# A change to a kernel

A Trainium2 kernel in Tile. Each change is traced through the code before it is run; then its result is given, and at the end why.

## The inputs

From the reference program:

~~~python
D_MODEL = 1024
BATCH = 1
SEQ = 256
DEPTH = 2
N_MEM = 256
HEAD_DIM = 64
ROT_DIM = HEAD_DIM // 4
ROPE_THETA = 500000.0
EPS = 1e-6
NEG_INF = -1e30
N_MIXERS = 3
A_HEADS = D_MODEL // HEAD_DIM
A_WIDTH = A_HEADS * HEAD_DIM
A_PATTERNS = ((128, 1), (512, 4), (2048, 16))
A_BLOCK = 64
B_HEADS = D_MODEL // (2 * HEAD_DIM)
B_WIDTH = B_HEADS * 2 * HEAD_DIM
B_QBLOCK = 128
C_HEADS = D_MODEL // HEAD_DIM
C_KV_HEADS = max(1, C_HEADS // 8)
C_GROUP = C_HEADS // C_KV_HEADS
C_Q_WIDTH = C_HEADS * HEAD_DIM
C_KV_WIDTH = C_KV_HEADS * HEAD_DIM
C_RADIUS = 128
C_BLOCK = 128
X_HEADS = 4
X_HEAD_DIM = D_MODEL // X_HEADS
_FF_RAW = -(-8 * D_MODEL // 3)
D_FF = -(-_FF_RAW // 256) * 256
N_A = len(range(0, DEPTH, N_MIXERS))
N_B = len(range(1, DEPTH, N_MIXERS))
N_C = len(range(2, DEPTH, N_MIXERS))
N_META = 16
DN_HEADS = 4
DN_DK = 128
DN_DV = 128
DN_KEY = DN_HEADS * DN_DK
DN_VAL = DN_HEADS * DN_DV
CONV_W = 4
CHUNK = 64
SA_HEADS = 8
SA_DH = 64
SA_W = SA_HEADS * SA_DH
def setup_inputs(seed=0):
    out = dict(first_inputs(seed))
    for name, value in second_inputs(seed + 1).items():
        if name != "x":
            out[name + "_2"] = value
    return out
def setup_inputs(seed=0):
    import zlib
    import numpy as np
    out = dict(_drawn_inputs(seed))
    spreads = {}
    factors = {'b_lam_q1': 5.668, 'dn_norm_g_2': 6.242, 'b_grp_2': 8.0, 'b_rtr_2': 4.083}
    for name, (base, spread) in spreads.items():
        noise = np.random.default_rng([zlib.crc32(name.encode()), seed]).standard_normal(out[name].shape)
        drawn = base * np.exp(spread * noise) if base else spread * noise
        out[name] = __import__('jax').numpy.asarray(drawn.astype(out[name].dtype))
    for name, factor in factors.items():
        out[name] = (out[name] * factor).astype(out[name].dtype)
    return out
~~~

## The kernel

This version passes the check below. Parts that the changes do not touch are left out, as marked.

~~~python
import contextlib
import itertools
import math
import numpy as np
import concourse.bass as bass
from concourse import mybir
F32 = mybir.dt.float32
F32R = mybir.dt.float32r
BF16 = mybir.dt.bfloat16
I32 = mybir.dt.int32
AF = mybir.ActivationFunctionType
ALU = mybir.AluOpType
AX = mybir.AxisListType
PSUM = bass.MemoryType.PSUM
D = 1024
S = 256
# ... lines 17 to 22 left out
def bcast_dram(ap, parts=128):
# ... lines 24 to 42 left out
        self.tc, self.nc, self.I = tc, nc, I
# ... lines 44 to 53 left out
    def turn(self, out, x, ident):
        self.nc.tensor.transpose(out, x, ident)
# ... lines 56 to 58 left out
    def copy(self, out, in_, scale=None):
# ... lines 60 to 74 left out
            x = self.act.tile([128, 2 * n, 512], F32R, name="hi" + tag, tag=tag)
            out += [x[:, 2 * i:2 * i + 2, :] for i in range(n)]
        return out
    def split(self, src, shape, g=None, hi=None):
# ... lines 79 to 81 left out
        lo = self.spl.tile(shape, F32R, name="wlo", tag="wlo")
# ... lines 83 to 96 left out
    def parts(self, w, c0, n, g=None, held=()):
        his = self.held(held if HELD else ())
        wv = w.rearrange("(k p) f -> p k f", p=128)
        got = {}
        def part(q):
            if q not in got:
                b = slice(2 * q, 2 * q + 2)
                raw = self.raw.tile([128, 2, n], F32, name="raw", tag="raw")
                self.nc.sync.dma_start(raw, wv[:, b, c0:c0 + n])
                got[q] = self.split(raw, [128, 2, n], None if g is None else g[:, b], his[q] if his else None)
            return got[q]
        return part
    def quarter(self, part, q, KB, ps, xh, xl):
        hi, lo = part(q)
# ... lines 111 to 115 left out
        part = self.parts(w, c0, n, g)
# ... lines 117 to 127 left out
        parts = [self.parts(w, c0, n, g, () if i else held) for i, c0 in enumerate(cs)]
# ... lines 129 to 150 left out
        nc.scalar.activation(junk, x, AF.Square, accum_out=ss)
# ... lines 152 to 154 left out
        hi = self.xp.tile([128, 8, 128], F32R, name="xTh", tag="xTh")
        lo = self.xp.tile([128, 8, 128], F32R, name="xTl", tag="xTl")
# ... lines 157 to 179 left out
        g = self.scr.tile([128, D], F32, name="gb", tag="gb", bufs=1)
# ... lines 181 to 188 left out
        nc.scalar.activation(junk, y, AF.Square, accum_out=st["ss"][:, half:half + 1])
# ... lines 190 to 200 left out
        st = [{}, {}]
# ... lines 202 to 223 left out
    nc, I = c.nc, c.I
    pos_i = c.cst.tile([128, 2], I32, name="pos_i")
    pos = c.cst.tile([128, 2], F32, name="pos")
# ... lines 227 to 260 left out
    tmp = c.cst.tile([128, 2, 8], F32, name="rtmp")
# ... lines 262 to 270 left out
    sh = [128, 8, 8]
# ... lines 272 to 306 left out
    st = {}
# ... lines 308 to 342 left out
    def turn(u, st):
        pt = c.pa.tile([128, 4, 128], F32, name="psP", tag="a")
        for i in range(2):
            for kt in range(2):
                c.turn(pt[:, 2 * i + kt, :], st["P"][:, i, kt * 128:(kt + 1) * 128], c.ident)
        st["PT"] = c.scr.tile([128, 4, 128], F32, name="PT", tag="PT", bufs=3)
        c.copy(st["PT"], pt)
# ... lines 350 to 373 left out
    nc, I = c.nc, c.I
    lam_init = 0.8 - 0.6 * math.exp(-0.3 * 1)
    lv = c.act.tile([128, 4, 64], F32, name="lv", tag="o0")
    for i, nm in enumerate(("b_lam_q1", "b_lam_k1", "b_lam_q2", "b_lam_k2")):
# ... lines 378 to 418 left out
    def turn(u, st):
        pt = c.pa.tile([128, 4, 128], F32, name="psP", tag="a")
        for i in range(2):
            for kt in range(2):
                c.turn(pt[:, 2 * i + kt, :], st["P"][:, i, kt * 128:(kt + 1) * 128], c.ident)
        st["PT"] = c.scr.tile([128, 4, 128], F32, name="PT", tag="PT", bufs=3)
        c.copy(st["PT"], pt)
# ... lines 426 to 450 left out
    nc, I = c.nc, c.I
# ... lines 452 to 476 left out
def cross(c, i, kv, gpost):
    nc, I = c.nc, c.I
# ... lines 479 to 482 left out
        tmp = c.scr.tile([128, 512], F32, name="qtmp", tag="qtmp", bufs=2)
        c.copy(tmp, ps, scale=r16[t])
# ... lines 485 to 488 left out
    def scores(u, st):
        t, hp = u
        P = st["P"] = c.scr.tile([128, 2, S], F32, name="P", tag="P", bufs=3)
# ... lines 492 to 499 left out
        nc.vector.tensor_reduce(m, ps, axis=AX.X, op=ALU.max, negate=True)
# ... lines 501 to 503 left out
    def turn(u, st):
        pt = c.pa.tile([128, 4, 128], F32, name="psP", tag="a")
        for j in range(2):
            for kt in range(2):
                c.turn(pt[:, 2 * j + kt, :], st["P"][:, j, kt * 128:(kt + 1) * 128], c.ident)
        st["PT"] = c.scr.tile([128, 4, 128], F32, name="PT", tag="PT", bufs=3)
        c.copy(st["PT"], pt)
# ... lines 511 to 525 left out
def ffn(c, i, gpost):
    nc, I = c.nc, c.I
# ... lines 528 to 532 left out
    NJ = DFF // 256
    post = [{}, {}]
    def down(js, hTs):
        ws = []
        for j in js:
            ws.append([])
            for half in range(2):
                raw = c.raw.tile([128, 2, 512], F32, name="raw", tag="raw")
                nc.sync.dma_start(raw, wd[:, 2 * j:2 * j + 2, half * 512:(half + 1) * 512])
                ws[-1].append(c.split(raw, [128, 2, 512]))
        last = js[-1] == NJ - 1
        order = [(half, t) for half in range(2) for t in range(2)]
        if last:
            order = [(half, t) for t in range(2) for half in range(2)]
        for half, t in order:
            for j, w, hT in zip(js, ws, hTs):
                for b in range(2):
                    c.mm3(ys[t][half], hT[0][:, b, t * 128:(t + 1) * 128], hT[1][:, b, t * 128:(t + 1) * 128],
                          w[half][0][:, b, :], w[half][1][:, b, :], j == 0 and b == 0, j == NJ - 1 and b == 1)
            if last:
                with c.tc.high_priority(PRIO):
                    c.post_half(ys[t][half], gpost, post[t], half)
                    if half:
                        c.post_end(t, post[t])
    def quarters(j, held=()):
        his = c.held(held if HELD else ())
        got = {}
        def part(q):
            if q not in got:
                b = slice(2 * q, 2 * q + 2)
                raw = c.raw.tile([128, 2, 512], F32, name="raw", tag="raw")
                nc.sync.dma_start(raw[:, :, 0:256], wgu[:, b, j * 256:(j + 1) * 256])
                nc.sync.dma_start(raw[:, :, 256:512], wgu[:, b, DFF + j * 256:DFF + (j + 1) * 256])
                got[q] = c.split(raw, [128, 2, 512], gin[:, b], his[q] if his else None)
            return got[q]
        return part
    def up(j, gu, part, q, t):
        c.quarter(part, q, 8, gu[t], *xT[t])
    def act(gu):
        hh = c.scr.tile([128, 2, 256], F32, name="hh", tag="P", bufs=3)
        for t in range(2):
            sg = c.scr.tile([128, 256], F32, name="sg", tag="sg", bufs=2)
            nc.scalar.activation(sg, gu[t][:, 0:256], AF.Silu, scale=rs[t])
            nc.vector.scalar_tensor_tensor(hh[:, t, :], gu[t][:, 256:512], rs[t], sg, op0=ALU.mult, op1=ALU.mult)
        pt = c.pa.tile([128, 2, S], F32, name="psh", tag="a")
        for t in range(2):
            for b in range(2):
                c.turn(pt[:, b, t * 128:(t + 1) * 128], hh[:, t, b * 128:(b + 1) * 128], c.ident)
        hTh = c.scr.tile([128, 2, S], F32R, name="hTh", tag="PT", bufs=3)
        hTl = c.scr.tile([128, 2, S], F32R, name="hTl", tag="hTl", bufs=2)
        nc.scalar.copy(hTh, pt)
        nc.vector.tensor_sub(hTl, pt, hTh.bitcast(F32))
        return hTh, hTl
    hTs = {}
    first = [[None, None] for _ in range(2)]
    parts = [quarters(0, ("qT", "kT")), quarters(1, ("mkT", "mv0", "mv1"))]
    for t, q in staggered(8):
        j, q = q // 4, q % 4
        if q == 0:
            first[j][t] = c.pa.tile([128, 512], F32, name="psgu", tag="a")
# ... lines 593 to 596 left out
    for j in range(2, NJ):
        gu = [c.pa.tile([128, 512], F32, name="psgu", tag="a") for _ in range(2)]
        part = quarters(j)
# ... lines 600 to 606 left out
def block1(c, dump=None):
    tc, nc, I = c.tc, c.nc, c.I
    with (
        tc.tile_pool(name="xp", bufs=4) as xp,
        tc.tile_pool(name="scr", bufs=2) as scr, tc.tile_pool(name="pa", bufs=4, space=PSUM) as pa,
        tc.tile_pool(name="py", bufs=4, space=PSUM) as py, tc.tile_pool(name="c1", bufs=1) as cst,
    ):
        c.xp, c.scr, c.pa, c.py, c.cst = xp, scr, pa, py, cst
# ... lines 615 to 620 left out
        for n, nm in enumerate(("mem_pre_g", "mem_kv_g", "ffn_pre_g")):
# ... lines 622 to 650 left out
def consts():
    i = np.arange(S)
    d = np.abs(i[:, None] - i[None, :])
    cnt = (d <= 64).astype(np.int32) + ((d % 4 == 0) & (d <= 256)) + ((d % 16 == 0) & (d <= 1024))
    lnc = np.where(cnt > 0, np.log(np.maximum(cnt, 1)), NEG).astype(np.float32)
    inv = (np.float32(500000.0) ** (-np.arange(0, 16, 2, dtype=np.float32) / 16)).astype(np.float32)
    return {"k_lnc": lnc, "k_invf": np.tile(inv, (128, 1)).astype(np.float32), "k_ident": np.eye(128, dtype=np.float32)}
NM = 16
W = S + NM
# ... lines 660 to 666 left out
def consts2(extra=None):
    p = np.arange(128)[:, None]
    j, i64 = p % 64, np.arange(64)[None, :]
    parts = {}
# ... lines 671 to 692 left out
class Area:
# ... lines 694 to 702 left out
    def at(self, o, shape):
        n = int(np.prod(shape[1:]))
        a, t = next((a, t) for a, b, t in self.t if a <= o < b)
        x = t[0:shape[0], o - a:o - a + n]
        return x if len(shape) == 2 else x.rearrange("p (a b) -> p a b", b=shape[2])
    def get(self, tag, shape):
        o, size, n = self.PLACES[tag]
        i = self.n.get(tag, 0)
# ... lines 711 to 717 stand in the diff
        self.G = 4 * len(tiles)
        self.parts = bases[-1] + n
        self.t0, self.t1 = tiles[0], tiles[-1] + 1
    def groups(self):
        for ti, t in enumerate(self.tiles):
# ... lines 723 to 728 left out
class Mixer2:
    def __init__(self, c, l, last):
        self.c, self.l, self.last = c, l, last
        self.k = c.k
        self.have = set()
        self.tiles = [0, 1] if last else [0, 1, 2]
# ... lines 735 to 738 left out
        while not all(n in self.have for n in names):
            yield WAIT
    def plan(self):
        out = [("small", 0, self.ev_small)]
        where = {"k": (512, self.ev_conv), "q": (0, self.ev_conv), "v": (1024, self.ev_conv),
                 "iq": (3592, self.ev_rope), "sq": (2056, self.ev_rope), "sk": (2568, self.ev_rope),
                 "sv": (3080, self.ev_copy), "z": (1536, self.ev_copy)}
        for nm in ORDER:
# ... lines 747 to 749 left out
    def wsplit(self, src):
        c, nc = self.c, self.c.nc
        hi = c.spl.tile([128, 8, 128], F32R, name="whi", tag="whi")
        lo = c.spl.tile([128, 8, 128], F32R, name="wlo", tag="wlo")
# ... lines 754 to 775 left out
    def projections(self):
# ... lines 777 to 783 left out
        for i, (nm, c0, ev) in enumerate(plan):
            split(i)
            hi, lo = splits.pop(i)
# ... lines 787 to 812 left out
        nc.scalar.activation(o, ps, AF.Copy, scale=cw[:, 36 + blk:37 + blk])
# ... lines 814 to 832 left out
        nc.scalar.activation(x, ps, AF.Copy, scale=1.0 if nm == "sk" else 0.125)
# ... lines 834 to 852 left out
        self.gates = c.gates[:, :, self.l, :]
# ... lines 854 to 884 left out
        for B in (BX, BM):
# ... lines 886 to 888 left out
                nc.tensor.matmul(pg[b:b + n, 0, B.t0:B.t1, :], k("U")[b:b + n, 0:n], g, start=True, stop=True)
# ... lines 890 to 893 left out
        for B in (BX, BM):
# ... lines 895 to 909 left out
        for B in (BX, BM):
# ... lines 911 to 932 left out
    def mat(self, B, tag="mat"):
        c, sh = self.c, [B.parts, B.G, B.n]
        if B is BX:
            return c.ar.get(tag + "64", sh)
        return c.mat.tile(sh, F32, name=tag + "16", tag=tag, bufs=8 if tag == "mat" else 1)
# ... lines 938 to 964 left out
        n, G, P = B.n, B.G, B.parts
        gv = lambda v: v[0:P, B.t0:B.t1, :].rearrange("p t h -> p (t h)")[:, :, None].to_broadcast([P, G, n])
        I64 = k("I64")[0:P, None, 0:n].to_broadcast([P, G, n])
# ... lines 968 to 980 left out
        n, G, P = B.n, B.G, B.parts
        FL = yield from self.factors(B, pool)
        bc = lambda m: m[0:P, None, 0:n].to_broadcast([P, G, n])
# ... lines 984 to 989 left out
        TT, T = self.mat(B), self.mat(B)
        nc.vector.tensor_mul(TT, LT, bc(k("L1")))
        nc.vector.tensor_sub(TT, bc(k("I64")), TT)
# ... lines 993 to 1000 left out
            nc.tensor.matmul(pt[b:b + n, g, :], TT[b:b + n, g, :], k("I64")[b:b + n, 0:n],
                             start=True, stop=True, skip_group_check=True)
# ... lines 1003 to 1034 left out
        n, G, P = B.n, B.G, B.parts
# ... lines 1036 to 1045 left out
        n, G = B.n, B.G
# ... lines 1047 to 1069 left out
        sc = c.sm.tile([128, 2, 3, 4], F32, name="ksc", tag="ksc")
# ... lines 1071 to 1184 left out
            on = c.tmp.tile([128, 4, 128], F32, name="on", tag="t2")
# ... lines 1186 to 1227 left out
    def index(self, t):
        c, nc, k = self.c, self.c.nc, self.k
        nk = NM + 128 * (t + 1)
        c0 = COL[t][0]
        acc = c.ar.get("acc", [128, W])
        for b in range(4):
            pss = [c.pB.tile([128, W], F32, name="psi", tag="a") for _ in range(2)]
            for j in range(2):
                nc.tensor.matmul(pss[j][:, 0:nk], self.iqT[64 * j:64 * j + 64, b, c0:c0 + 128],
                                 self.ikT[64 * j:64 * j + 64, 0:nk], start=True, stop=True)
            for j in range(2):
                h = 2 * b + j
                r = c.ar.get("rel", [128, W])
                nc.scalar.activation(r[:, 0:nk], pss[j][:, 0:nk], AF.Relu)
                if h == 0:
                    nc.vector.tensor_scalar(acc[:, 0:nk], r[:, 0:nk], self.iw[:, t, 0:1], None, op0=ALU.mult)
                else:
                    nc.vector.scalar_tensor_tensor(acc[:, 0:nk], r[:, 0:nk], self.iw[:, t, h:h + 1], acc[:, 0:nk],
                                                   op0=ALU.mult, op1=ALU.add)
            yield
        nc.vector.tensor_add(acc[:, nk - 128:nk], acc[:, nk - 128:nk], k("caus"))
        m8 = c.sm.tile([128, 8], F32, name="m8", tag="m8", bufs=2)
        for i in range(8):
            nc.vector.max(m8, acc[:, 0:nk])
            nc.vector.match_replace(out=acc[:, 0:nk], in_to_replace=m8, in_values=acc[:, 0:nk], imm_value=-3e38)
            if i % 2:
                yield
        nc.vector.tensor_scalar(acc[:, 0:nk], acc[:, 0:nk], -2e38, NEG, op0=ALU.is_gt, op1=ALU.mult)
        nc.vector.tensor_add(acc[:, nk - 128:nk], acc[:, nk - 128:nk], k("caus"))
        return acc
# ... lines 1258 to 1261 left out
        mx = c.sm.tile([128, 8], F32, name="dmx", tag="dmx", bufs=2)
# ... lines 1263 to 1322 left out
    def attend_meta(self):
        c, nc, k = self.c, self.c.nc, self.k
        sh = [NM, 4, NM]
        den = c.sm.tile([128, 8], F32, name="dden", tag="dden", bufs=2)
        mx = c.sm.tile([128, 8], F32, name="dmx", tag="dmx", bufs=2)
        Pm = c.tmp.tile([128, 8, NM], F32, name="Pm", tag="Pm", bufs=2)
        hv = lambda x, j: x[0:NM].rearrange("p (b j) -> p j b", j=2)[:, j, :]
        for j in range(2):
# ... lines 1331 to 1334 left out
            P = Pm[0:NM].rearrange("p (b j) k -> p j b k", j=2)[:, j]
# ... lines 1336 to 1345 left out
    def transposed(self):
# ... lines 1347 to 1350 left out
        for t in (0, 1, 2) if self.l else (0, 2, 1):
# ... lines 1352 to 1355 left out
            for k0 in ((0,) if t == 2 else (0, 4)):
# ... lines 1357 to 1361 left out
                hi, lo = (x[:, k0:k0 + kn, c0:c0 + n] for x in c.xT)
                nc.scalar.copy(hi, ps)
                nc.vector.tensor_sub(lo, ps, hi.bitcast(F32))
    def transposed_side(self):
# ... lines 1366 to 1374 left out
        hi, lo = (x[:, :, 0:NM] for x in c.xT)
# ... lines 1376 to 1422 left out
    def w_mms(self, ps, t, kb0, hi, lo):
        c0, n = COL[t]
        for j in range(2):
            kb = kb0 + j
            self.c.mm3(ps[0:n], self.mixT[0][:, kb, c0:c0 + n], self.mixT[1][:, kb, c0:c0 + n], hi[:, j, :], lo[:, j, :],
                       kb == 4, kb == 3)
    def w_first(self):
# ... lines 1430 to 1432 left out
        for half in range(2):
            yield from self.need("kv")
            parts = self.w_slab(half, 1)
# ... lines 1436 to 1443 left out
    def out(self):
# ... lines 1445 to 1447 left out
        hT = [c.big.tile([128, 4, W], F32, name="zT"), c.big.tile([128, 3, 512], F32, name="vb")]
        hT[1] = hT[1].rearrange("p t e -> p (t e)")[:, 0:4 * W].rearrange("p (k w) -> p k w", w=W)
        c.ahead(False)
        order, pl = [2, 0, 1] if 2 in self.tiles else [0, 1], {}
        for half in range(2):
            parts = slabs[half]
            ws = {}
# ... lines 1455 to 1476 left out
        self.c, self.st, self.small = c, {}, small
    def rows(self, which, l, g, b):
        nc, I = self.c.nc, self.c.I
# ... lines 1480 to 1498 left out
        self.c.nc.scalar.activation(h, h, AF.Identity, scale=r[0:n, 1:2], bias=r[0:n, 2:3])
# ... lines 1500 to 1513 left out
        st = self.st[2] = self.small.tile([128, 2, 6], F32, name="lst", tag="lst", bufs=3)
# ... lines 1515 to 1528 left out
def setup2(c, per):
# ... lines 1530 to 1534 left out
    c.ones = per.tile([128, 128], F32, name="ones")
    nc.vector.memset(c.ones, 1.0)
    c.ar = Area(per)
def setup2_rows(c, per):
# ... lines 1539 to 1541 left out
    c.gates = per.tile([128, 2, 2, 4], F32, name="gates")
    for l in range(2):
        nc.sync.dma_start(c.crow[49 * l:49 * l + 48, :], c.I["conv_w_2"][l].rearrange("w (b p) -> (w b) p", p=128))
        nc.sync.dma_start(c.crow[49 * l + 48:49 * l + 49, :], c.I["dn_norm_g_2"][l:l + 1, :])
# ... lines 1546 to 1581 stand in the diff
        m = c.ms.tile([128, N], F32, name=name + "m")
        nc.vector.tensor_reduce(m, x, axis=AX.X, op=ALU.max)
        t = c.ms.tile(sh, F32, name=name + "t")
        io = self.k("ior")[:, None, 0:n].to_broadcast(sh)
        nc.vector.tensor_tensor(t, x, m[:, :, None].to_broadcast(sh), op=ALU.is_equal)
        nc.vector.tensor_mul(t, t, io)
        i = c.ms.tile([128, N], F32, name=name + "i")
        nc.vector.tensor_reduce(i, t, axis=AX.X, op=ALU.min)
# ... lines 1590 to 1612 left out
    def logits(self, hT, t, half, ps, r=None):
# ... lines 1614 to 1616 left out
        for kb in range(4):
# ... lines 1618 to 1626 left out
    def route(self):
        c, nc, k, N, l, I = self.c, self.c.nc, self.k, self.N, self.l, self.c.I
        ms = c.ms
        self.hh = c.mx.tile([128, N, D], F32R, name="hhi", tag="hhi", bufs=1)
        self.hl = c.mx.tile([128, 2, D], F32R, name="hlo", tag="hlo", bufs=1)
        order = [2, 0, 1] if N == 3 else [0, 1]
# ... lines 1633 to 1658 left out
        gp = ms.tile([128, N], F32, name="gp")
        nc.vector.tensor_reduce(gp, t4, axis=AX.X, op=ALU.add)
        nc.vector.reciprocal(gp, gp)
        if N == 3:
            nc.vector.tensor_scalar(og[:, 2, :], og[:, 2, :], k("v16"), None, op0=ALU.mult)
# ... lines 1664 to 1684 left out
        pc = c.pY.tile([32, 1], F32, name="psn", tag="y")
        for t in range(N):
            nc.tensor.matmul(pc, Mf[:, t, :], c.ones16[:, 0:1], start=t == 0, stop=t == N - 1)
        key0 = ms.tile([128, N, 4], F32, name="key0")
# ... lines 1689 to 1692 left out
        self.key0 = key0
        self.ogb, self.pc, self.pp = ogb, pc, pp
# ... lines 1695 to 1697 left out
        g12 = self.g12 = ms.tile([128, 2, N], F32, name="g12")
        nc.vector.tensor_scalar(g12[:, 0], ex, 1.0, None, op0=ALU.add)
        nc.vector.reciprocal(g12[:, 0], g12[:, 0])
        nc.vector.tensor_mul(g12[:, 0], g12[:, 0], gp)
        nc.vector.tensor_mul(g12[:, 1], g12[:, 0], ex)
        if N == 3:
            nc.vector.tensor_scalar(g12[:, :, 2], g12[:, :, 2], k("v16"), None, op0=ALU.mult)
# ... lines 1705 to 1741 stand in the diff
        Gg = ms.tile([128, 1, N, 8], F32, name="Gg")
        nc.vector.tensor_reduce(Gg[:, 0], G.rearrange("p n g e -> p n e g"), axis=AX.X, op=ALU.add)
        v2 = ms.tile([128, 2, N, 8], F32, name="v2")
        nc.vector.tensor_mul(v2, self.o12, Gg.to_broadcast([128, 2, N, 8]))
        v = ms.tile([128, 2, N], F32, name="v")
        nc.vector.tensor_reduce(v, v2, axis=AX.X, op=ALU.add)
        if N == 3:
            nc.vector.tensor_scalar(v[:, :, 2], v[:, :, 2], k("out16"), None, op0=ALU.add)
            nc.vector.tensor_copy(v[64:64 + NM, :, 2], v[0:NM, :, 2])
        sh = [128, 2, N, NB]
        a = ms.tile(sh, F32, name="a")
        w = ms.tile(sh, F32, name="w")
        nc.vector.tensor_sub(a, v[:, :, :, None].to_broadcast(sh), k("io64b")[:, None, None, :].to_broadcast(sh))
        nc.vector.scalar_tensor_tensor(w, a, -OFF, a, op0=ALU.mult, op1=ALU.max)
        self.key = ms.tile([128, N, NB], F32, name="key")
        nc.vector.tensor_tensor(self.key, w[:, 0], w[:, 1], op=ALU.min)
        nc.vector.scalar_tensor_tensor(a, w, 63.5, self.g12[:, :, :, None].to_broadcast(sh), op0=ALU.is_lt, op1=ALU.mult)
        nc.vector.tensor_add(a[:, 0], a[:, 0], a[:, 1])
# ... lines 1760 to 1774 stand in the diff
            nc.sync.dma_start(r[:, :, 0:256], w("w1_2")[:, 4 * i:4 * i + 4, :])
# ... lines 1776 to 1801 stand in the diff
        terms = [(h, t) for t in range(2) for h in (self.hh, self.hl)] + ([(self.hh, 2)] if N == 3 else [])
        for u in us:
            ps = c.pX.tile([128, 2, n], F32, name="psxg", tag="x")
            for j in range(2):
                kb = 2 * u + j
                for i, (h, t) in enumerate(terms):
                    nc.tensor.matmul(ps[:, j, :], h[:, t, kb * 128:(kb + 1) * 128], Og[:, t, :],
# ... lines 1809 to 1811 left out
            nc.vector.tensor_scalar(xg[:, 2 * u + 1, :], ps[:, 1, :], g[:, 2 * u + 1:2 * u + 2], b[:, 2 * u + 1:2 * u + 2],
                                    op0=ALU.mult, op1=ALU.add)
    def back(self, Og, n, Os):
        c, nc, N = self.c, self.c.nc, self.N
        ps = c.pX.tile([128, self.no], F32, name="psO", tag="x")
        for t in range(N):
            m = 128 if t < 2 else 96
            c.turn(ps[0:n, 128 * t:128 * t + m], Og[0:m, t, :].bitcast(F32), c.ident[0:m, 0:m])
# ... lines 1820 to 1825 stand in the diff
        for u in us:
# ... lines 1827 to 1833 stand in the diff
        gu = st.pop("gu")
        gu = gu.rearrange("p (i a b) -> p i a b", i=2, b=128)
        sg = c.mx.tile([128, 2, 128], F32, name="sgm", tag="sgm")
        hm = st["hm"] = c.mx.tile([128, 2, 128], F32, name="hm", tag="hm") if hm is None else hm
        nc.scalar.activation(sg[0:n], gu[0:n, 0], AF.Silu)
        nc.vector.scalar_tensor_tensor(hm[0:n], gu[0:n, 1], gs[0:n], sg[0:n], op0=ALU.mult, op1=ALU.mult)
    def turn(self, st, n, hT=None):
        c, nc = self.c, self.c.nc
        pt = c.pX.tile([128, 2, 128], F32, name="psht", tag="x")
        hm = st.pop("hm")
        for b in range(2):
            c.turn(pt[:, b, 0:n], hm[0:n, b, :], c.ident[0:n, 0:n])
        st["hT"] = c.mx.tile([128, 2, 128], F32, name="hmT", tag="hmT") if hT is None else hT
# ... lines 1847 to 1858 stand in the diff
            yl = c.mx.tile([128, 512], F32R, name="yl", tag="yl")
# ... lines 1860 to 1866 stand in the diff
        for half, (yh, yl) in enumerate(ys):
            pool, tag = (c.pG, "g") if ln and half else (c.pS, "s")
            for t in range(2):
                ps = pool.tile([128, 512], F32, name="pssc", tag=tag)
                nc.tensor.matmul(ps, Os[0:n, 128 * t:128 * t + 128], yh[0:n], start=True, stop=False)
                nc.tensor.matmul(ps, Os[0:n, 128 * t:128 * t + 128], yl[0:n], start=False, stop=True)
                hs = c.hs[t][:, half * 512:half * 512 + 512]
                nc.vector.tensor_add(hs, hs, ps)
                if ln:
                    ln.stats(t, half)
        rs = [ln.factors(t) for t in range(2)] if ln else None
        if self.N == 3:
            ps = (c.pY if ln else c.pS).tile([64, 512], F32, name="pssm", tag="y" if ln else "s")
            for i in range(2):
                for half in range(2):
                    nc.tensor.matmul(ps, Os[0:n, 256 + 32 * half:320 + 32 * half], ys[half][i][0:n],
                                     start=(i, half) == (0, 0), stop=(i, half) == (1, 1))
            nc.vector.tensor_add(self.meta, self.meta, ps)
            if ln:
                ln.side(self.meta)
        if ln:
            for t in range(2):
                ln.finish(t, rs[t])
# ... lines 1890 to 1916 stand in the diff
        self.parts = self.parts + [c.mx.tile([128, 2048], F32, name="wx%d" % i, bufs=1) for i in range(self.n - 12)]
        many = lambda n, shape, dt, nm: [c.mx.tile(shape, dt, name=nm + str(i), tag=nm + str(i), bufs=1) for i in range(n)]
        self.xg = many(2, [128, 8, 256], F32, "xg")
        self.Og = many(2, [128, N, 256], F32R, "Og")
        self.no = 256 if N == 2 else 352
        self.Os = many(4, [128, self.no], F32R, "Os")
        if N == 3:
            self.meta = c.hs[2][0:64, 0:512]
# ... lines 1925 to 1971 stand in the diff
    c.router = []
# ... lines 1973 to 1982 left out
    with nc.allow_non_contiguous_dma(reason="gains as columns"):
        for l in range(2):
            for i, nm in enumerate(("ln1_g_2", "ln1_b_2")):
                nc.sync.dma_start(c.lncol[:, l, i, :], I[nm][l].rearrange("(k p) -> p k", p=128))
        c.ln2col = per.tile([128, 2, 8], F32, name="ln2col")
        for i, nm in enumerate(("ln2_g_2", "ln2_b_2")):
            nc.sync.dma_start(c.ln2col[:, i, :], I[nm][0].rearrange("(k p) -> p k", p=128))
# ... lines 1990 to 1996 stand in the diff
    pool = lambda nm, bufs, **k: c.tc.tile_pool(name=nm, bufs=bufs, reuse_waits="tile", **k)
    with (
        pool("mx", 2) as c.mx, pool("ms", 1) as c.ms,
        pool("pX", 2, space=PSUM) as c.pX, pool("pG", 2, space=PSUM) as c.pG,
        pool("pY", 2, space=PSUM) as c.pY, pool("pS", 2, space=PSUM) as c.pS,
    ):
        with c.tc.manual_schedule(engines={mybir.EngineType.SP}) if SPM else contextlib.nullcontext():
# ... lines 2004 to 2010 left out
def body(tc, I, out):
    nc = tc.nc
    c = Ctx(tc, nc, I)
    with tc.tile_pool(name="per", bufs=1) as per:
# ... lines 2015 to 2019 left out
        with (
            tc.tile_pool(name="act", bufs=1) as c.act, tc.tile_pool(name="raw", bufs=RAWS) as raw,
            tc.tile_pool(name="spl", bufs=HIS) as spl, tc.tile_pool(name="small", bufs=3) as small,
# ... lines 2023 to 2025 left out
        with tc.tile_pool(name="per2", bufs=1, reuse_waits="tile") as per2:
# ... lines 2027 to 2051 left out
    arrays, I = {}, {}
    for name, a in given.items():
        arrays[f"in_{name}_dram"] = a
        I[name] = nc.dram_tensor(f"in_{name}_dram", a.shape, mybir.dt.from_np(a.dtype), kind="ExternalInput").ap()
# ... lines 2056 to 2060 left out
~~~

## The check

Each version is built for the chip and then run in the instruction-level simulator with its race detector on. The run must end, and the outputs must be finite and agree with the reference within bounds. A version can fail by a data race, a semaphore race, a deadlock, NaN or inf, wrong values, a read of memory that it has not written, or a refusal by the build. The simulator fills memory that was never written with NaN and refuses most reads of bytes that still belong to an earlier tile. Tile gives a tile its slot at its first write; tiles of one tag take their slots in the order in which the code first writes them, while other ready work may be reordered; a deadlock over slots is found when the kernel is built.

## Change 1, to the kernel above

~~~diff
--- before.py
+++ after.py
@@ -711,7 +711,7 @@
         self.n[tag] = i + 1
         return self.at(o + size * (i % n), shape)
     def parts(self):
-        return [self.at(2048 * i, [128, 2048]) for i in range(12)]
+        return [self.at(2048 * i, [128, 2048]) for i in (6, 7, 8, 0, 1, 2, 3, 4, 5, 9, 10, 11)]
 class Blk:
     def __init__(self, bases, n, tiles, levels):
         self.bases, self.n, self.tiles, self.levels = bases, n, tiles, levels
@@ -1546,36 +1546,47 @@
     nc.sync.dma_start(c.gates[:, 0], bcast_dram(c.I["a_log_2"]))
     nc.sync.dma_start(c.gates[:, 1], bcast_dram(c.I["dt_bias_2"]))
 NE, DE = 32, 256
-NP = NE // 2
-NB = NE + 8
-FIRST = (0, 8, 16, 24, 4, 12, 20, 28)
+FIRST = (0, 8, 16, 24, 12)
 NF = len(FIRST)
-OFF = 1000.0
+BIG = 3
+SMALL = 24
+FREE = BIG + SMALL
+GROUPS = [2] * ((NF + BIG) // 2) + [4] * (SMALL // 4)
+START = [sum(GROUPS[:g]) for g in range(len(GROUPS) + 1)]
+NG = len(GROUPS)
+MAIN = START[NG]
+OVER = 20
+NB = MAIN + OVER
+OFF = 100000.0
 SPM = 1
 def consts3():
     p = np.arange(128)[:, None]
     q = np.arange(128)[None, :]
     row = lambda x: np.tile(np.asarray(x), (128, 1))
     first = np.isin(np.arange(NE), FIRST)
-    return {"Us128": p < q, "io64": row(np.arange(64)), "ior": row(np.arange(8) - 100), "v16": p < NM,
-            "out16": 1e5 * (p >= NM), "io64b": row(64 * np.arange(NB)), "iob": row(np.arange(NB)),
-            "st0": row(64 * (NF - first)), "g64": row(64 * np.argsort(FIRST)),
-            "few": np.where(p < NE, np.where(first[p % NE], 1e9, 0.5), 0), "own": q[:, 0:4] // 2 == p // 64}
-def part_places(n):
-    of = lambda p, i: [(p, i, b) for b in range(2)] if 0 <= p < NP else []
-    freed = [x for p in range(NP + 1) for x in of(p, 0) + of(p, 1) + of(p - 1, 2)]
-    out = {}
-    for k, x in enumerate(x for p in range(NP) for i in range(3) for x in of(p, i)):
-        out[x] = k if k < n else out[freed[k - n]]
-    rest = [k for k in range(n) if k not in (out[NP - 1, 2, 0], out[NP - 1, 2, 1])]
-    out.update({(NP, i, b): rest[2 * i + b] for i in range(3) for b in range(2)})
-    return out
+    num = np.array([FIRST.index(e) if e in FIRST else 0 for e in range(NE)])
+    b = np.arange(NB)
+    big = np.where((b >= NF) & (b < NF + BIG), b - NF, np.where(b >= MAIN, b - MAIN + BIG, -1000))
+    return {"io64": row(np.arange(64)), "ior": row(np.arange(8) - 100), "v16": p < NM,
+            "out16": 1e5 * (p >= NM), "io64b": row(64 * b), "iob1": row(b + 1), "big": row(big), "iop": p,
+            "st64": np.where(p < NE, 64 * first[p % NE], 0), "r64": row(64 * first), "rnum": row(64 * num),
+            "rfree": row(64 * NF - 64 * first), "own2": q[:, 0:4] // 2 == p // 64, "own4": q[:, 0:8] // 2 == p // 32}
+def parts(g):
+    return [(g, i, b) for i in range(3) for b in range(GROUPS[g])]
+USED = [x for g in range(NG) for x in parts(g)]
+LOADED = [x for g in range(NG) for x in sorted(parts(g), key=lambda x: START[g] < NF <= START[g] + x[2])]
+AHEAD = 12
+LATE = 2
 class Moe:
     def __init__(self, c, l, tiles):
         self.c, self.l, self.tiles, self.N = c, l, tiles, len(tiles)
         self.k = c.k
         self.n = 14 if l == 0 else 15
-        self.order = part_places(self.n)
+        self.at = {}
+        for k, x in enumerate(LOADED):
+            self.at[x] = k if k < self.n else self.at[USED[k - self.n]]
+        last = [self.at[x] for x in parts(NG - 1)]
+        self.spare = [k for k in range(self.n) if k not in last]
     def onehot(self, x, n, name, oh=None):
         c, nc, N = self.c, self.c.nc, self.N
         sh = [128, N, n]
@@ -1705,37 +1716,69 @@
     def blocks(self):
         c, nc, k, N = self.c, self.c.nc, self.k, self.N
         ms = c.ms
+        col = lambda nm: ms.tile([32, 1], F32, name=nm)
+        row = lambda nm: ms.tile([128, 32], F32, name=nm)
         pos = ms.tile([128, N, 32], F32, name="pos")
         nc.vector.tensor_copy(pos, self.pp)
-        first = lambda x: x.rearrange("p n (g e) -> p n g e", e=4)[:, :, :, 0]
-        cnt = ms.tile([32, 1], F32, name="cnt")
-        nx = ms.tile([32, 1], F32, name="nx")
-        nc.vector.tensor_copy(cnt, self.pc)
-        nc.vector.tensor_scalar(nx, cnt, k("few")[0:32], None, op0=ALU.is_gt)
-        for j in (1, 2, 3, 4):
-            nc.vector.scalar_tensor_tensor(nx, cnt, 64.0 * j + 0.5, nx, op0=ALU.is_gt, op1=ALU.add)
-        px = c.pX.tile([128, 33], F32, name="psx", tag="x")
-        nc.tensor.matmul(px[:, 0:32], nx.to_broadcast([32, 128]), k("Us")[0:32, 0:32], start=True, stop=True)
-        nc.tensor.matmul(px[0:32, 32:33], k("U")[0:32, 0:32], nx, start=True, stop=True)
-        S = ms.tile([128, 32], F32, name="S")
-        nc.vector.scalar_tensor_tensor(S, px[:, 0:32], 64.0, k("st0"), op0=ALU.mult, op1=ALU.add)
-        inc = ms.tile([32, 1], F32, name="inc")
-        nc.vector.tensor_scalar(inc, px[0:32, 32:33], float(NF), None, op0=ALU.add)
+        r, t = col("r"), col("t")
+        bs = ms.tile([32, 2], F32, name="bs")
+        nc.vector.tensor_scalar(r, self.pc, k("st64")[0:32], 0.0, op0=ALU.subtract, op1=ALU.max)
+        nc.vector.tensor_scalar(bs[:, 0:1], r, 32.5, None, op0=ALU.is_gt)
+        for j in (2, 3, 4):
+            nc.vector.scalar_tensor_tensor(bs[:, 0:1], r, 64.0 * j - 31.5, bs[:, 0:1], op0=ALU.is_gt, op1=ALU.add)
+        nc.vector.scalar_tensor_tensor(t, bs[:, 0:1], -64.0, r, op0=ALU.mult, op1=ALU.add)
+        nc.vector.tensor_scalar(bs[:, 1:2], t, 0.5, None, op0=ALU.is_gt)
+        px = c.pX.tile([128, 97], F32, name="psx", tag="x")
+        for i, (j, m) in enumerate(((0, k("Us")[0:32, 0:32]), (0, k("I64")[0:32, 0:32]), (1, k("Us")[0:32, 0:32]),
+                                    (0, c.ones[0:32, 0:1]))):
+            n = m.shape[1]
+            nc.tensor.matmul(px[:, 32 * i:32 * i + n], bs[:, j:j + 1].to_broadcast([32, 128]), m, start=True, stop=True)
+        nb = ms.tile([128, 2], F32, name="nb")
+        nc.vector.tensor_scalar(nb[:, 0:1], px[:, 96:97], float(BIG), None, op0=ALU.min)
+        nc.vector.tensor_scalar(nb[:, 1:2], px[:, 96:97], -float(BIG), 0.0, op0=ALU.add, op1=ALU.max)
+        LB, L, o, sB = row("LB"), row("L"), row("o"), row("sB")
+        nc.vector.tensor_copy(LB, px[:, 0:32])
+        nc.vector.tensor_copy(L, px[:, 32:64])
+        nc.vector.tensor_scalar(sB, px[:, 64:96], nb[:, 0:1], None, op0=ALU.add)
+        nc.vector.tensor_scalar(o, sB, FREE - 0.5, nb[:, 1:2], op0=ALU.is_ge, op1=ALU.mult)
+        nc.vector.tensor_add(sB, sB, o)
+        lo, hi, sc = col("lo"), col("hi"), col("sc")
+        j32 = ms.tile([32, 32], F32, name="j32")
+        for src, dst in ((LB, lo), (sB, sc)):
+            nc.vector.tensor_tensor_reduce(out=j32, in0=src[0:32], in1=k("I64")[0:32, 0:32], scale=1.0, scalar=0.0,
+                                           op0=ALU.mult, op1=ALU.add, accum_out=dst)
+        nc.vector.tensor_add(hi, lo, bs[:, 0:1])
+        nc.vector.scalar_tensor_tensor(sc, sc, NF + 1.0, bs[:, 1:2], op0=ALU.add, op1=ALU.mult)
         le = ms.tile([32, NB + 1], F32, name="le")
-        nc.vector.tensor_scalar(le[:, 0:NB], k("iob")[0:32], inc, None, op0=ALU.is_ge)
-        nc.vector.tensor_copy(le[:, NB:NB + 1], nx)
-        G = ms.tile([128, N, 32], F32, name="G")
-        nc.vector.tensor_add(G, pos, S[:, None, :].to_broadcast([128, N, 32]))
-        d = ms.tile([128, 1, NF], F32, name="d8")
-        nc.vector.tensor_sub(d, k("g64")[:, None, :], first(S[:, None, :]))
-        m = ms.tile([128, N, NF], F32, name="m8")
-        nc.vector.scalar_tensor_tensor(m, first(pos), 63.5, d.to_broadcast([128, N, NF]), op0=ALU.is_lt, op1=ALU.mult)
-        nc.vector.tensor_add(first(G), first(G), m)
+        e = le[:, 0:NB]
+        nc.vector.tensor_scalar(e, k("big")[0:32], lo, None, op0=ALU.is_ge)
+        nc.vector.scalar_tensor_tensor(e, k("big")[0:32], hi, e, op0=ALU.is_lt, op1=ALU.mult)
+        nc.vector.scalar_tensor_tensor(e, k("iob1")[0:32], sc, e, op0=ALU.is_equal, op1=ALU.add)
+        nc.vector.tensor_reduce(le[:, NB:NB + 1], le[:, MAIN:NB], axis=AX.X, op=ALU.add)
         pe = c.pX.tile([1, NB + 1], F32, name="pse", tag="x")
-        nc.tensor.matmul(pe, c.ones[0:32, 0:1], le, start=True, stop=True)
+        nc.tensor.matmul(pe[:, 0:NB], k("iop")[0:32], le[:, 0:NB], start=True, stop=True)
+        nc.tensor.matmul(pe[:, NB:NB + 1], c.ones[0:32, 0:1], le[:, NB:NB + 1], start=True, stop=True)
         self.ii = ms.tile([1, NB + 1], I32, name="ii")
-        nc.vector.tensor_scalar(self.ii[:, 0:NB], pe[:, 0:NB], NE - 1.0, None, op0=ALU.min)
-        nc.vector.tensor_scalar(self.ii[:, NB:NB + 1], pe[:, NB:NB + 1], float(NF), None, op0=ALU.add)
+        nc.vector.tensor_copy(self.ii, pe)
+        T = row("T")
+        nc.vector.scalar_tensor_tensor(T, L, 64.0, k("r64"), op0=ALU.mult, op1=ALU.add)
+        nc.vector.tensor_sub(sB, sB, L)
+        nc.vector.scalar_tensor_tensor(sB, sB, 64.0, k("rfree"), op0=ALU.mult, op1=ALU.add)
+        nc.vector.scalar_tensor_tensor(LB, LB, 64.0, k("rfree"), op0=ALU.mult, op1=ALU.add)
+        bc = lambda x: x[:, None, :].to_broadcast([128, N, 32])
+        G, m = (ms.tile([128, N, 32], F32, name=nm) for nm in "Gm")
+        nc.vector.tensor_add(G, pos, bc(LB))
+        nc.vector.tensor_scalar(G, G, 64.0 * (NF + BIG) - 0.5, 64.0 * (MAIN - NF - BIG), op0=ALU.is_ge, op1=ALU.mult)
+        nc.vector.tensor_sub(LB, LB, sB)
+        nc.vector.tensor_add(G, G, bc(LB))
+        nc.vector.tensor_tensor(m, pos, bc(T), op=ALU.is_lt)
+        nc.vector.tensor_mul(G, G, m)
+        nc.vector.tensor_add(G, G, bc(sB))
+        nc.vector.tensor_tensor(m, pos, bc(k("r64")), op=ALU.is_lt)
+        nc.vector.tensor_add(pos, pos, G)
+        nc.vector.tensor_sub(G, bc(k("rnum")), G)
+        nc.vector.tensor_mul(G, G, m)
+        nc.vector.tensor_add(G, G, pos)
         s4 = [128, N, 4, 8]
         G = G.rearrange("p n (g e) -> p n g e", e=8)
         nc.vector.tensor_mul(G, G, self.ogb)
@@ -1760,15 +1803,15 @@
         self.C = ms.tile([128, N, NB, 2], F32R, name="C")
         nc.scalar.copy(self.C[:, :, :, 0], a[:, 0])
         nc.vector.tensor_sub(self.C[:, :, :, 1], a[:, 0], self.C[:, :, :, 0].bitcast(F32))
-    def places(self, p):
-        return [[self.parts[self.order[p, i, b]].rearrange("p (k f) -> p k f", f=D if i == 2 else 512) for i in range(3)]
-                for b in range(2)]
-    def load(self, p, b, i, e):
+    def place(self, k, i):
+        return self.parts[k].rearrange("p (k f) -> p k f", f=D if i == 2 else 512)
+    def places(self, g):
+        return [[self.place(self.at[g, i, b], i) for i in range(3)] for b in range(GROUPS[g])]
+    def load(self, r, i, e):
         c, nc, I, l = self.c, self.c.nc, self.c.I, self.l
         def w(nm):
             a = I[nm][l, e] if isinstance(e, int) else I[nm][l][bass.ds(e, 1)].rearrange("a k f -> (a k) f")
             return a.rearrange("(k p) f -> p k f", p=128)
-        r = self.places(p)[b][i]
         if i == 2:
             nc.sync.dma_start(r, w("w2_2"))
         else:
@@ -1776,26 +1819,25 @@
             nc.sync.dma_start(r[:, :, 256:512], w("w3_2")[:, 4 * i:4 * i + 4, :])
     def ahead(self, rest):
         self.parts = self.c.ar.parts()
-        for p in range(2):
-            for i in range(3):
-                for b in range(2):
-                    if rest == ((p, i, b) == (1, 1, 0)):
-                        self.load(p, b, i, FIRST[2 * p + b])
+        for k, (g, i, b) in enumerate(LOADED[0:AHEAD]):
+            if rest == (k == LATE):
+                self.load(self.place(k, i), i, FIRST[START[g] + b])
     def slots(self, b, n, Og, key=None):
         nc, k = self.c.nc, self.k
         key = self.key if key is None else key
-        sh = [128, n, 64]
+        sh = [128, n, Og.shape[2] // n]
         for t in range(self.N):
-            nc.vector.tensor_tensor(Og[:, t, :].rearrange("p (e s) -> p e s", e=n), k("io64")[:, None, :].to_broadcast(sh),
+            nc.vector.tensor_tensor(Og[:, t, :].rearrange("p (e s) -> p e s", e=n),
+                                    k("io64")[:, None, 0:sh[2]].to_broadcast(sh),
                                     key[:, t, b:b + n, None].to_broadcast(sh), op=ALU.is_equal)
-    def gates(self, p, Og, gs):
-        c, nc = self.c, self.c.nc
-        gp = c.pX.tile([128, 4], F32, name="psgt", tag="x")
+    def gates(self, b, n, Og, gs):
+        c, nc = self.c, self.c.nc
+        gp = c.pX.tile([128, 2 * n], F32, name="psgt", tag="x")
         for t in range(self.N):
-            nc.tensor.matmul(gp, Og[:, t, :], self.C[:, t, 2 * p:2 * p + 2, :], start=t == 0, stop=t == self.N - 1)
-        j = c.ms.tile([128, 4], F32, name="jg", tag="jg", bufs=2)
-        nc.vector.tensor_tensor_reduce(out=j, in0=gp, in1=self.k("own"), scale=1.0, scalar=0.0, op0=ALU.mult, op1=ALU.add,
-                                       accum_out=gs)
+            nc.tensor.matmul(gp, Og[:, t, :], self.C[:, t, b:b + n, :], start=t == 0, stop=t == self.N - 1)
+        j = c.ms.tile([128, 8], F32, name="jg", tag="jg", bufs=2)
+        nc.vector.tensor_tensor_reduce(out=j[:, 0:2 * n], in0=gp, in1=self.k("own%d" % n), scale=1.0, scalar=0.0,
+                                       op0=ALU.mult, op1=ALU.add, accum_out=gs)
     def gather(self, Og, xg, n, us):
         c, nc, N = self.c, self.c.nc, self.N
         g, b = (c.lncol[:, self.l, i, :] for i in range(2))
@@ -1820,6 +1862,7 @@
         nc.scalar.copy(Os[0:n], ps[0:n])
     def up(self, st, xg, ws, us):
         c, nc = self.c, self.c.nc
+        n = 128 // len(ws)
         if "gu" not in st:
             st["gu"] = c.pG.tile([128, 512], F32, name="psgu", tag="g")
         gu = st["gu"]
@@ -1827,7 +1870,7 @@
             for j in range(4):
                 kb = 4 * u + j
                 for b, w in enumerate(ws):
-                    nc.tensor.matmul(gu[64 * b:64 * b + 64], xg[:, kb, 64 * b:64 * b + 64], w[u][:, j, :],
+                    nc.tensor.matmul(gu[n * b:n * b + n], xg[:, kb, n * b:n * b + n], w[u][:, j, :],
                                      start=kb == 0, stop=kb == 7, skip_group_check=True)
     def act(self, st, gs, n, hm=None):
         c, nc = self.c, self.c.nc
@@ -1847,12 +1890,12 @@
         nc.scalar.copy(st["hT"][:, :, 0:n], pt[:, :, 0:n])
     def down(self, st, ws, n):
         c, nc = self.c, self.c.nc
-        hT, st["y"] = st.pop("hT"), []
+        hT, st["y"], s = st.pop("hT"), [], n // len(ws)
         for half in range(2):
             py = c.pY.tile([128, 512], F32, name="psy", tag="y")
             for fb in range(2):
                 for b, w in enumerate(ws):
-                    end = nc.tensor.matmul(py[64 * b:64 * b + 64], hT[:, fb, 64 * b:64 * b + 64],
+                    nc.tensor.matmul(py[s * b:s * b + s], hT[:, fb, s * b:s * b + s],
                                      w[2][:, fb, half * 512:half * 512 + 512], start=fb == 0, stop=fb == 1,
                                      skip_group_check=True)
             yh = c.mx.tile([128, 512], F32R, name="yh", tag="yh")
@@ -1860,7 +1903,6 @@
             nc.scalar.copy(yh[0:n], py[0:n])
             nc.vector.tensor_sub(yl[0:n], py[0:n], yh[0:n].bitcast(F32))
             st["y"].append((yh, yl))
-        return end
     def scatter(self, st, Os, n, ln=None):
         c, nc = self.c, self.c.nc
         ys = st.pop("y")
@@ -1890,27 +1932,36 @@
     def number(self, i, top, **k):
         return self.c.nc.values_load(self.ii[0:1, i:i + 1], min_val=0, max_val=top,
                                      skip_runtime_bounds_check_because="from whole numbers in that range", **k)
-    def load_pair(self, p, at=None):
-        es = [FIRST[2 * p + b] if p < NF // 2 else self.number(2 * p + b, NE - 1, engines=[mybir.EngineType.SP]) for b in range(2)]
-        for i in range(3):
-            for b in range(2):
-                self.load(p if at is None else at, b, i, es[b])
+    def refill(self, used):
+        while self.loaded < min(self.n + used, len(LOADED)):
+            g, i, b = x = LOADED[self.loaded]
+            B = START[g] + b
+            if B not in self.es:
+                self.es[B] = FIRST[B] if B < NF else self.number(B, NE - 1, engines=[mybir.EngineType.SP])
+            self.load(self.place(self.at[x], i), i, self.es[B])
+            self.loaded += 1
     def further(self, nb, p):
         c = self.c
         with c.tc.If(nb > 2 * p):
-            self.load_pair(p, NP)
-            Og, xg, Os, st = self.Og[1][:, :, 0:128], self.xg[1][:, :, 0:128], self.Os[1], {}
-            self.slots(2 * p, 2, Og)
-            self.gates(p, Og, self.gs[1])
+            es = [self.number(MAIN + 2 * p + b, NE - 1, engines=[mybir.EngineType.SP]) for b in range(2)]
+            def part(i):
+                r = [self.place(self.spare[b], i) for b in range(2)]
+                for b in range(2):
+                    self.load(r[b], i, es[b])
+                return r
+            Og, xg, Os, gs, st = self.Og[1][:, :, 0:128], self.xg[1][:, :, 0:128], self.Os[2], self.gs[2], {}
+            self.slots(MAIN + 2 * p, 2, Og)
+            self.gates(MAIN + 2 * p, 2, Og, gs)
             self.gather(Og, xg, 128, range(4))
             self.back(Og, 128, Os)
-            self.up(st, xg, self.places(NP), range(2))
+            for u in range(2):
+                self.up(st, xg, [{u: r} for r in part(u)], (u,))
             tmp = self.xg[1][:, :, 128:256]
-            self.act(st, self.gs[1], 128, tmp[:, 0:2])
+            self.act(st, gs, 128, tmp[:, 0:2])
             self.turn(st, 128, tmp[:, 2:4])
-            self.down(st, self.places(NP), 128)
+            self.down(st, [{2: r} for r in part(2)], 128)
             self.scatter(st, Os, 128)
-            if p + 1 < NB // 2:
+            if p + 1 < OVER // 2:
                 self.further(nb, p + 1)
     def run(self, nxt):
         c, nc, l, N = self.c, self.c.nc, self.l, self.N
@@ -1925,47 +1976,49 @@
         self.gs = many(4, [128, 1], F32, "gs")
         self.route()
         st = {}
-        def quad(q, part):
+        def two(q, part):
             Og, xg = self.Og[q % 2], self.xg[q % 2]
+            b, n = START[2 * q], GROUPS[2 * q]
             ogs = [Og[:, :, 128 * i:128 * i + 128] for i in range(2)]
             if part == 0:
-                self.slots(4 * q, 4, Og, None if q else self.key0)
+                self.slots(b, 2 * n, Og, None if q else self.key0)
             self.gather(Og, xg, 256, (2 * part, 2 * part + 1))
             if q == 0 and part:
                 self.blocks()
             if part == (q == 0):
                 for i in range(2):
-                    self.gates(2 * q + i, ogs[i], self.gs[(2 * q + i) % 4])
+                    self.gates(b + n * i, n, ogs[i], self.gs[(2 * q + i) % 4])
             self.back(ogs[part], 128, self.Os[(2 * q + part) % 4])
-        quad(0, 0)
-        tokens = lambda p: self.xg[p // 2 % 2][:, :, 128 * (p % 2):128 * (p % 2) + 128]
-        for p in range(NP):
-            if p > 1:
-                self.load_pair(p)
-            w, st[p] = self.places(p), {}
-            self.up(st[p], tokens(p), w, (0,))
-            if p:
-                self.turn(st[p - 1], 128)
-            else:
-                quad(0, 1)
-            self.up(st[p], tokens(p), w, (1,))
-            self.act(st[p], self.gs[p % 4], 128)
-            if p:
-                self.down(st[p - 1], self.places(p - 1), 128)
-            if p < NP - 2:
-                quad(p // 2 + 1, p % 2)
-            if p == NP - 2:
-                gb = self.xg[0].rearrange("p k s -> p (k s)")
+        self.es, self.loaded, used = {}, AHEAD, 0
+        self.refill(0)
+        two(0, 0)
+        last = NG - 1
+        for g in range(NG):
+            if g == last:
+                self.scatter(st.pop(g - 1), self.Os[(g - 1) % 4], 128)
+                self.further(self.number(NB, OVER), 0)
+                gb = self.xg[1].rearrange("p k s -> p (k s)")
                 ln = LayerNorm(c, c.ms)
                 ln.rows(2, l, gb[:, 0:D], gb[:, D:2 * D])
-            if p:
-                self.scatter(st.pop(p - 1), self.Os[(p - 1) % 4], 128)
-        last = NP - 1
-        self.further(self.number(NB, NB), NP)
+            w, st[g] = self.places(g), {}
+            xg = self.xg[g // 2 % 2][:, :, 128 * (g % 2):128 * (g % 2) + 128]
+            for u in range(2):
+                self.up(st[g], xg, w, (u,))
+                if g == u == 0:
+                    two(0, 1)
+                used += len(w)
+                self.refill(used)
+            self.act(st[g], self.gs[g % 4], 128)
+            if 0 < g < last:
+                self.scatter(st.pop(g - 1), self.Os[(g - 1) % 4], 128)
+            if g < NG - 2:
+                two(g // 2 + 1, g % 2)
+            self.turn(st[g], 128)
+            self.down(st[g], w, 128)
+            used += len(w)
+            self.refill(used)
         if nxt:
             nxt.ahead()
-        self.turn(st[last], 128)
-        self.down(st[last], self.places(last), 128)
         self.scatter(st.pop(last), self.Os[last % 4], 128, ln)
 def setup3(c, per):
     nc, I = c.nc, c.I
@@ -1990,7 +2043,10 @@
     c.ones16 = per.tile([128, 128], BF16, name="ones16")
     nc.vector.memset(c.ones16, 1.0)
     c.Us16 = per.tile([128, 128], BF16, name="Us16")
-    nc.vector.tensor_copy(c.Us16, c.k("Us128"))
+    nc.vector.memset(c.Us16, 0.0)
+    nc.vector.memset(c.Us16[0:64, 64:128], 1.0)
+    for i in (0, 64):
+        nc.vector.tensor_copy(c.Us16[i:i + 64, i:i + 64], c.k("Us")[i:i + 64])
     c.rt = per.tile([128, 2, 36], F32, name="rt")
     c.lg = per.tile([128, 3, 36], F32, name="lg")
 def block2_moe(c, m, nxt):
~~~

### Trace

1. Hunks in order.
 - `Area.parts`: the same twelve 2048-element slices, listed as 6, 7, 8, 0..5, 9..11.
 - Constants: five FIRST experts, `GROUPS`, `START`, `MAIN`, `NB`, `OVER`, new `k` names; `Us128`, `iob`, `st0`, `g64`, `few`, `own` go. `Moe.__init__` builds `at` and `spare`.
 - `blocks`: new block numbering; PSUM `px` [128,97] and `pe` [1,NB+1] on tag "x"; new `ms` tiles.
 - `place`, `load`, `ahead`, `slots`, `gates`: group width becomes a parameter.
 - `up`, `down`: 64-wide column pieces become 128/len(ws).
 - `refill`, `further`, `run`: weights stream through `at`; new order of turn, down, scatter.
 - `setup3`: `Us16` built from `Us`.

2. Numbers. NF=5, BIG=3, SMALL=24. GROUPS = four 2s and six 4s, NG=10. START = 0,2,4,6,8,12,16,20,24,28,32, so MAIN=32, NB=52. LOADED has 4·6+6·12 = 96 entries.

3. Do the reordered area slices touch an area still in use? `rest == (k == LATE)` holds back k=2, now slice 8. Formerly (1,1,0) was held back, with k = 6+2 = 8, also slice 8. The other eleven stay in the same `ahead(False)` call and only their order differs. None is needed to finish another. Closed.

4. Is `at` well formed? USED and LOADED differ only inside group 2 (entries 12..17): LOADED puts (2,0,0),(2,1,0),(2,2,0) before the b=1 parts. With n=14, `self.at[USED[k - self.n]]` looks back 14 entries, past that shuffle. `refill` stops at n+used, so LOADED[k] is issued only once USED[k-n] was read. Tile then orders the DMA after that matmul.

5. Streaming trips. `refill(0)` issues entries 12, 13 (and 14 when n=15), all block 4, whose expert is `FIRST[4]`; `self.ii` is not needed. At g=0, u=0, `two(0, 1)` runs `blocks` before `used += len(w)` and `refill(2)`. Entry 15 is (2,0,1) and calls `number(5)`, after `ii` has its writer. Entering g=4, used=24 and loaded=38, so entries 24..35 of group 4 are in. Entering g=9, used=84 and loaded=96. No load waits for a use that needs a later load.

6. `blocks`, counts. r = max(count − 64·first, 0). Big count is the thresholds 32.5, 96.5, 160.5, 224.5. r=33 gives 1 big and t=−31, no small; r=65 gives 1 big and 1 small of 1; r=272 gives 4 big and t=16. No small exceeds 32, which fits a 32-slot block.

7. `px`: columns 0..31 take the exclusive prefix of bigs, 32..63 the counts, 64..95 the prefix of smalls, 96 the total. 97 columns cover the write at 32·3 with n=1. Each is a single start/stop matmul on its own columns, so clearing accumulation bits does no harm; the Trainium skill says that clear leaves data alone. `Us` served as an exclusive prefix in the removed `S`, so its meaning is fixed.

8. Do block table and token address agree? Big index L<3 means block 5+L; the table has `b - NF`. For L≥3, the address adds 64·24, giving block 32+(L−3); the table has `b - MAIN + BIG`. Small index s = nb0+prefix gives block 5+s, with `nb1` added from 27 on: first overflow small at 32+nb1, behind the big overflows. `sc` is (s+6)·has_small and meets `iob1` = b+1 at b=s+5. They agree.

9. The in-place arithmetic. For pos<T, G becomes shift+LB−sB, then +sB, leaving shift+LB; otherwise sB remains. sB = 64(s−L)+64·NF−64·first, so pos+sB lands on block 5+s, slot pos−64first−64L. For pos<r64, `pos+G` plus `rnum−G` gives pos+rnum. Right. Out-of-block `a` is at most −1 or at least 64, outside the slot range, so OFF=100000 changes no match.

10. Can overflow exceed 20 blocks? Bigs plus smalls beyond 27 are overflow. With at most 544 assignments, at most 32 experts have one block, and each additional block costs another 64: about 40 in all, 13 over. `further` covers MAIN+2p up to 51, inside `ii` [1,53]; the 53rd entry sums `le[:, MAIN:NB]`.

11. Operands in `blocks`: tensor_scalar takes [P,1] scalars and immediates; no vector instruction has two PSUM tensors. The diagonal read multiplies src[0:32] by `I64`[0:32,0:32] with accum_out, all starting at partition 0. `ii` converts exact whole numbers. Unassigned blocks read expert 0, within range.

12. Group of four in `up`: `gu[32b:32b+32]` starts at 0, 32, 64, 96, M=32. The skill's TensorE page lists those start partitions for column tiles, and its PSUM page says clearing is per bank and 32-partition quadrant. The four interleaved chains, each with its own `start`, therefore do not clear one another. Different column tiles may share a bank; K=128 rules out distinct row tiles. `down` with s=32 is the same.

13. Slots and gates: for q=2, b=8, 2n=8, Og width 256/8=32, so `io64[0:32]`. `gp` is [128,8], C[:,t,b:b+4,:] gives 8, and `own4` selects columns c//2 == p//32. For pairs, 64 and `own2`. `j` [128,8] is sliced to 2n. Consistent.

14. Double buffers. `two(q,·)` runs at g=2q−2 and 2q−1. At g=2, `two(2,0)` writes xg[0], gs[0], gs[1], Os[0]: groups 0 and 1 have finished up and act, and group 0's scatter was at g=1. At g=3, Os[1] follows group 1's scatter at g=2. The last call, at g=7, is `two(4,1)`, covering group 9. y tiles: scatter(g−1) precedes down(g), so two yh and two yl suffice.

15. `further` at g=9 uses Og[1], xg[1], Os[2], gs[2]; group 9 uses xg[0], Os[1], gs[1]. Spare slots exclude group 9's twelve, leaving 2 or 3, and their old contents were read by g=8. Parts 0, 1, 2 reuse the two spares in turn, each load following its reader. `gb` = xg[1] comes after `further`. The nested If depth grows to 10; two SP numbers per level look modest, and the allocator's limit is not printed.

16. `Us16`: zero, ones at [0:64, 64:128], strict triangles on both diagonal blocks; this equals p<q over 128, provided `Us` is 64 wide and repeats by p % 64, as `j, i64 = p % 64, np.arange(64)` indicates. The zero memset precedes the copies on overlapping bytes.

17. Unseen: `key0` (lines 1689-1692) and possible tag clashes of "r", "t", "o", "m" with the left-out part of `route`. `key0` keeps four entries, and FIRST[0:4] is unchanged. `ms` growth is about 2 KiB; no total can be formed.

18. Weighing: no traced place fails. The riskiest new access is the refill of a weight slot in the shuffled group 2 order, closed by `self.loaded < min(self.n + used, len(LOADED))` with `at` following USED. The residue is unseen space, tag names and registers. A pass is expected.

Verdict before the run: it passes the check (chance of passing: 79 in 100).

### Result

The version passed the check.

## Why change 1 passed

A near version deadlocked:

~~~text
DeadlockException: Deadlock detected!
Tile yh_12184 (needed by I-12072, BassTileConditionalBlock from kernel.py::1945) is waiting for a slot of tag 'yh' (without tag= or offset=, a tile's tag is its name) of pool 'mx' (bufs=2); all of that tag's slots are held by yh_12046, yh_12059.
If the tiles on a line above must be live at the same time, raise bufs= for their tag or give some of them another tag.
  line 2112, in kernel: with _tile.TileContext(nc, schedule_with_timeline_sim=True) as tc:
~~~

From that version to this one:

~~~diff
--- before.py
+++ after.py
@@ -1996,4 +1996,5 @@
         for g in range(NG):
             if g == last:
+                self.scatter(st.pop(g - 1), self.Os[(g - 1) % 4], 128)
                 self.further(self.number(NB, OVER), 0)
                 gb = self.xg[1].rearrange("p k s -> p (k s)")
@@ -2009,5 +2010,5 @@
                 self.refill(used)
             self.act(st[g], self.gs[g % 4], 128)
-            if g:
+            if 0 < g < last:
                 self.scatter(st.pop(g - 1), self.Os[(g - 1) % 4], 128)
             if g < NG - 2:
~~~

The easiest place to break was the slots of tag `yh`. `down` writes two `yh` tiles, one per half, and they stay live until `scatter` pops `st["y"]`; the message gives the tag `bufs=2`. `further` also calls `down`, inside `c.tc.If`, before group 9's own `down`.

In the near version group 8's scatter stood after `self.act(st[g], ...)`, guarded by `if g:`, so at g = 9 it followed `further`. The message says the `yh` tile "needed by I-12072, BassTileConditionalBlock" waits while both slots are held by `yh_12046` and `yh_12059`. In code order the last two `yh` tiles before the block are group 8's two halves, and moving that group's scatter ahead of the block is what cleared the deadlock. Tile schedules an If block as a discrete unit, and tiles of one tag take slots in code order. The block could not get its slot until group 8's scatter had read the tiles, and that scatter, written after the block, could not finish before it: both add into `c.hs`, and their PSUM tiles share the tag `s`, whose slots go in code order. These two rules come from the description of Tile; the slot count comes from the message.

The passing version writes `self.scatter(st.pop(g - 1), self.Os[(g - 1) % 4], 128)` before `self.further(self.number(NB, OVER), 0)` when `g == last`, and `0 < g < last` prevents a second scatter. Inside `further`, `self.scatter(st, Os, 128)` precedes the nested call, so each level frees its pair first. The deadlock was found while building, so no program reached a chip.

The trace in hindsight. Step 14 came nearest: "scatter(g−1) precedes down(g), so two yh and two yl suffice". That covers the groups only; neither it nor step 15 counted the `down` inside `further`, where the near version stopped. Step 18's weight-slot refill was not the tight place the near run shows.

Step 10 is false: "Bigs plus smalls beyond 27 are overflow". Step 8's own numbers send every big with L≥3 to block 32+(L−3), whatever the smalls. Sixteen experts outside FIRST with 33 assignments each (528 of 544) give 16 bigs and 13 overflow blocks though bigs plus smalls come to only 16; 13 still fits 20.

Step 16 on `Us` and step 17 rested on left-out lines; the pass settles space, names and register allocation for this build.

To carry over. When a conditional block allocates tiles of a tag that the surrounding loop also uses, count the tiles still live when the block is reached, and check that their last reader is written before the block.
